# A change to a kernel

A Trainium2 kernel in raw Bass. Each change is traced through the code before it is run; then its result is given, and at the end why.

## The inputs

From the reference program:

~~~python
D_MODEL = 1024
BATCH = 1
SEQ = 256
DEPTH = 1
DEC_BATCH = 8
DEC_SEQ = 1
PAST_LEN = 256
PAGE_SIZE = 128
HEAD_DIM = 64
N_HEADS = D_MODEL // HEAD_DIM
ATTN_WIDTH = N_HEADS * HEAD_DIM
ROT_DIM = HEAD_DIM // 4
ROPE_THETA = 500000.0
MOBA_BLOCK = 256
MOBA_TOPK = 3
Q_CHUNK = 64
SSM_HEAD_DIM = 64
SSM_WIDTH = D_MODEL
SSM_HEADS = SSM_WIDTH // SSM_HEAD_DIM
SSM_GROUPS = 2
D_STATE = 128
CONV_W = 4
SSD_CHUNK = 128
CONV_DIM = SSM_WIDTH + 2 * SSM_GROUPS * D_STATE
MIX_WIDTH = ATTN_WIDTH + SSM_WIDTH
IN_COLS = 3 * ATTN_WIDTH + SSM_WIDTH + CONV_DIM + SSM_HEADS
PEER_HEADS = 8
PEER_NKEYS = 128
PEER_EXPERTS = PEER_NKEYS * PEER_NKEYS
PEER_QDIM = 256
PEER_TOPK = 16
PEER_CHUNK = 256
EPS = 1e-6
NEG_INF = -1e30
kernel_name = 'hybrid_moba_ssd_peer_step'
~~~

The reference program's inputs, by name, type and shape:

~~~text
x_prompt: float32 [1, 256, 1024]
x_sample: float32 [8, 1, 1024]
cache_k: float32 [1, 20, 128, 16, 64]
cache_v: float32 [1, 20, 128, 16, 64]
page_table: int32 [8, 2]
state_conv: float32 [1, 8, 3, 1536]
state_ssm: float32 [1, 8, 16, 64, 128]
g_mix: float32 [1, 1024]
w_in: float32 [1, 1024, 5648]
conv_w: float32 [1, 4, 1536]
conv_b: float32 [1, 1536]
dt_bias: float32 [1, 16]
a_log: float32 [1, 16]
d_skip: float32 [1, 16]
g_attn: float32 [1, 1024]
g_ssd: float32 [1, 1024]
w_out: float32 [1, 2048, 1024]
g_ffn: float32 [1, 1024]
peer_wq: float32 [1, 1024, 2048]
peer_keys: float32 [1, 8, 2, 128, 128]
peer_u: float32 [1, 16384, 1024]
peer_v: float32 [1, 16384, 1024]
g_final: float32 [1024]
~~~

## The kernel

This version passes the check below. Parts that the changes do not touch are left out, as marked.

~~~python
import math
from contextlib import ExitStack
import numpy as np
import concourse.bass as bass
from concourse import mybir
ALU = mybir.AluOpType
ACT = mybir.ActivationFunctionType
F32 = mybir.dt.float32
F32R = mybir.dt.float32r
BF16 = mybir.dt.bfloat16
U32 = mybir.dt.uint32
I32 = mybir.dt.int32
AX_X = mybir.AxisListType.X
P = 128
D = 1024
KD = D // P
TP = 256
NB = 8
NT = TP + NB
TT = TP // P
TILES = TT + 1
HD = 64
# ... lines 23 to 26 left out
ROT = HD // 4
# ... lines 28 to 30 left out
X0, Z0 = 0, CONV_CH
Q0, K0, V0 = (Z0 + KD * n for n in (1, 2, 3))
B0, C0 = X0 + KD, X0 + KD + GROUPS
PROJ = 4 * KD + CONV_CH
MIXC = 2 * KD
PH = 8
NKEY = 128
# ... lines 38 to 43 stand in the diff
NEG = -1e30
GRP = 4
NG = NKEY // GRP
PIECE = 4 * P
RAW = 8
HL = 4
NPIECE = 2 * NKEY * D // PIECE
# ... lines 51 to 53 left out
GD = 16
# ... lines 55 to 59 left out
C_ID, C_ONE, C_IOTA, C_LAST, C_ROPS, C_AM, C_CM = np.cumsum([0, P, P, P, NT, NT, 3 * P]).tolist()
# ... lines 61 to 68 left out
def constants():
# ... lines 70 to 72 left out
    half = ROT // 2
    inv = (np.float32(500000.0) ** (-np.arange(half, dtype=np.float32) / np.float32(half))).astype(np.float32)
# ... lines 75 to 77 left out
    for h in (0, HD):
# ... lines 79 to 95 left out
def build(nc, t):
    ctx = ExitStack()
    with ctx:
        def sb(name, shape, dt=F32, where=ctx):
            return where.enter_context(nc.sbuf_tensor(name, shape, dt))
        def ps(name, where, shape=(P, 512)):
            return where.enter_context(nc.psum_tensor(name, list(shape), F32))
        stage_sems = []
        def sem(name):
            stage_sems.append(nc.alloc_semaphore(name=name))
            return stage_sems[-1]
# ... lines 107 to 115 left out
        res = sb("res", [P, KD, NT])
        rffn = sb("rffn", [P, NT])
        ig = sb("ig", [P, 3, NT])
        ident = cst[:, C_ID:C_ID + P]
# ... lines 120 to 123 left out
        def chain(eng, name):
            s, n = sem(name), [0]
# ... lines 126 to 148 left out
        with ExitStack() as early:
            proj = sb("proj", [P, PROJ, NT], where=early)
# ... lines 151 to 170 left out
        with ExitStack() as early:
            ssd = sb("ssd", [P, 2 * TT * GROUPS * P + 4 * TP + 8 * P], where=early)
            bcx = sb("bcx", [P, 2, TP], where=early)
            h0 = sb("h0", [P, P], where=early)
# ... lines 175 to 207 left out
        vtok = part(att, 2 * NT, TT, P)
        sc = part(att, 2 * NT + TP, 2, 3 * P)
        pt = part(att, 2 * NT + TP + 6 * P, 2, 3 * P)
        rr = part(att, 2 * NT + TP, 4, NT)
        cb, btok = part(ssd, 0, TT, GROUPS, P), part(ssd, 4 * P, TT, GROUPS, P)
        dec, wgt, xtok = part(ssd, 8 * P, 2, TP), part(ssd, 12 * P, 2, TP), part(ssd, 16 * P, TT, P)
        eb, cs, xw = part(ssd, 18 * P, 2, P), part(ssd, 20 * P, 2, P), part(ssd, 22 * P, TT, P)
# ... lines 215 to 227 left out
        hd = [ps(f"hd{i}", st) for i in range(2)]
        swb, bcp, xbp, yb = ps("swb", st), ps("bcp", st), ps("xbp", st), ps("yb", st)
# ... lines 230 to 232 left out
        def store(eng, dst, src, n=1):
            outs[0] += n
            return eng.dma_start(dst, src).then_inc(out_done, 16)
        x_in = [sem(f"x_in{n}") for n in range(4)]
        (cst_in, par_in, wdt_in, cmx_in, sel_in, old_in, ptab_in) = map(sem, (
            "cst_in", "par_in", "wdt_in", "cmx_in", "sel_in", "old_in", "ptab_in"))
        squared, summed, var1, root1, normed, pj_copied = map(sem, ("squared", "summed", "var1", "root1", "normed", "pj_copied"))
        dt_ready, dt_a, dt_b, dt_c, dt_d, dec_in, dd_exp, te_in, te_out, acs_ready, tok_ready, tok_copied = map(sem, (
            "dt_ready", "dt_a", "dt_b", "dt_c", "dt_d", "dec_in", "dd_exp", "te_in", "te_out", "acs_ready", "tok_ready",
            "tok_copied"))
        conv_done, silu_done, convs_done, silus_done, cb_ready, cb_copied, dd_done, dds_done, xdt_done, bc_ready, bc_copied, bc_kept, bc_in = map(
            sem, ("conv_done", "silu_done", "convs_done", "silus_done", "cb_ready", "cb_copied", "dd_done", "dds_done",
                  "xdt_done", "bc_ready", "bc_copied", "bc_kept", "bc_in"))
        hs_full = [sem(f"hs_full{s}") for s in range(HS)]
        hs_out = [sem(f"hs_out{s}") for s in range(HS)]
        decayed, fed, st_done, ys_done = map(sem, ("decayed", "fed", "st_done", "ys_done"))
        acs_kept, bcx_in, x_turned, x_copied, xw_ready, d_ready, eb_ready, e_ready, w_ready, hb_ready, h0_copied, h1_done, y_ready, y_done = map(
            sem, ("acs_kept", "bcx_in", "x_turned", "x_copied", "xw_ready", "d_ready", "eb_ready", "e_ready", "w_ready", "hb_ready",
                  "h0_copied", "h1_done", "y_ready", "y_done"))
        sw_free, qk_ready, s_ready, maxed, expd, p_ready, p_turned, pt_copied, o_ready, o_copied = map(sem, (
            "sw_free", "qk_ready", "s_ready", "maxed", "expd", "p_ready", "p_turned", "pt_copied", "o_ready",
            "o_copied"))
        page_full = [sem(f"page_full{s}") for s in range(NS)]
        (page_used, picked, zeroed, q_spread, own_ready, own_copied, max6, exp6, p6_ready, sel6_in, pt6_ready, pts_ready,
         v6_ready, v6_masked, o6_ready, att_s) = map(sem, (
             "page_used", "picked", "zeroed", "q_spread", "own_ready", "own_copied", "max6", "exp6", "p6_ready", "sel6_in",
             "pt6_ready", "pts_ready", "v6_ready", "v6_masked", "o6_ready", "att_s"))
        pre_s, pre_p, pre_l = map(sem, ("pre_s", "pre_p", "pre_l"))
        sums_read, o_hi, o_lo, o_used, mix_hi, mix_lo = map(sem, (
            "sums_read", "out_hi", "out_lo", "out_used", "mix_hi", "mix_lo"))
        raw_o = ring[:].rearrange("p s k n -> p (s k n)").rearrange("p (r n) -> p r n", r=RAW)
        (z_done, gated, sq_s, sum_s, var_s, root_s, mixed_s, sq_p, sum_p, var_p, root_p, mixed_p, sq_l, sum_l, var_l, root_l,
         mixed_l, res_done) = map(sem, (
# ... lines 266 to 270 left out
        with nc.Block() as block:
            @block.sync
            def _(sp):
                for n in range(4):
                    sp.dma_start(res[:, 2 * n:2 * n + 2], t["x"][:, 2 * n:2 * n + 2]).then_inc(x_in[n], 16)
# ... lines 276 to 364 left out
            def _(pool):
                pool.wait_ge(dds_done, 1)
                pool.wait_ge(xdt_done, 1)
                for c in range(KD):
                    s, g = c % HS, c * GROUPS // KD
                    pool.wait_ge(hs_full[s], 16 * (c // HS) + 16)
                    for h in range(HALF, NB + HALF, HALF):
                        b = slice(h - HALF, h)
                        dec = nc.gpsimd.tensor_tensor(hs[:, s, b], hs[:, s, b], dds[:, c, 0, b].unsqueeze(2).broadcast_to([P, HALF, P]),
# ... lines 374 to 399 left out
            def _(pe):
                opened(pe, *ring_used)
                pe.wait_ge(cst_in, 16)
                for k in range(KD):
                    pe.wait_ge(squared, k // 2 + 1)
                    mm = nc.tensor.matmul(hd[0][:, 0:NT], ones, sq[:, k], start=(k == 0), stop=(k == KD - 1))
                mm.then_inc(summed, 1)
                pe.wait_ge(wdt_in, 16)
                for k in range(KD):
                    pe.wait_ge(normed, k + 1)
                    mm = nc.tensor.matmul(hd[1][0:NH, 0:NT], wdt[:, k], xn[:, k], start=(k == 0), stop=(k == KD - 1))
# ... lines 411 to 418 left out
                    mm.then_inc(ring_used[s], 1)
                def scores(c):
                    if c == 0:
                        pe.wait_ge(bc_copied, 1)
                    else:
                        pe.wait_ge(o_copied, 2 * c)
# ... lines 425 to 435 stand in the diff
                        for n in range(3):
# ... lines 437 to 448 stand in the diff
                    else:
                        pe.wait_ge(h1_done, c)
                    pe.wait_ge(silu_done, 5 + c)
                    for k in range(TT):
                        mm = nc.tensor.transpose(xbp[:, k * P:(k + 1) * P], proj[:, X0 + c, k * P:(k + 1) * P], ident)
                    mm.then_inc(x_turned, 1)
# ... lines 455 to 458 left out
                        mm = nc.tensor.matmul(xbp[:, TP + k * P:TP + (k + 1) * P], btok[:, k, g], xw[:, k], start=True, stop=True)
                    mm.then_inc(hb_ready, 1)
                def mixed(c):
                    if c == 0:
                        pe.wait_ge(tok_copied, 1)
                    else:
# ... lines 465 to 475 stand in the diff
                    if i == 4:
                        pe.wait_ge(acs_ready, 1)
                        for k in range(TT):
                            for j, src in enumerate((acs, dth, dtw[:, 4])):
                                at = (k * 3 + j) * NH
                                mm = nc.tensor.transpose(yb[:, at:at + NH], src[:, k * P:(k + 1) * P], cst[0:NH, C_ID:C_ID + NH])
# ... lines 482 to 488 left out
                    if i == 6:
                        pe.wait_ge(silu_done, 4)
                        for k in range(TT):
                            for g in range(GROUPS):
                                tk = slice(k * P, (k + 1) * P)
                                at = (k * GROUPS + g) * P
                                nc.tensor.matmul(bcp[:, at:at + P], proj[:, B0 + g, tk], proj[:, C0 + g, tk], start=True, stop=True)
                                mm = nc.tensor.transpose(xbp[:, at:at + P], proj[:, B0 + g, tk], ident)
# ... lines 497 to 499 left out
                        for n, at in enumerate((B0, B0 + 1, C0, C0 + 1)):
                            mm = nc.tensor.transpose(hd[0][0:NB, n * P:(n + 1) * P], proj[:, at, TP:NT], ident)
# ... lines 502 to 572 left out
                nc.tensor.matmul(hd[0][:, 0:TP], ones, sq_att[:, 0, 0:TP], start=True, stop=True).then_inc(sum_p, 1)
# ... lines 574 to 594 left out
                def late_sums():
                    pe.wait_ge(var_p, 1)
                    pe.wait_ge(pre_l, 1)
                    nc.tensor.matmul(hd[0][:, 0:NB], ones, rr[:, 3, 0:NB], start=True, stop=True).then_inc(sum_l, 1)
# ... lines 599 to 618 left out
            def _(act):
# ... lines 620 to 624 left out
                for n in range(4):
                    act.wait_ge(x_in[n], 16)
                    nc.scalar.activation(sq[:, 2 * n:2 * n + 2], res[:, 2 * n:2 * n + 2], ACT.Square).then_inc(squared, 1)
                act.wait_ge(var1, 1)
                nc.scalar.activation(rstd[:, 0], rstd[:, 0], ACT.Sqrt).then_inc(root1, 1)
                def copy(i):
                    at = CT[i] if i < CONV_CH else (Q0, K0, V0, Z0)[(i - CONV_CH) % 4] + (i - CONV_CH) // 4
                    act.wait_ge(ring_used[i % RING], i // RING + 2)
                    nc.scalar.copy(proj[:, at, :], pj[i % 2][:, 0:NT]).then_inc(pj_copied, 1)
# ... lines 634 to 637 left out
                def silu_samples(n):
                    act.wait_ge(convs_done, n + 1)
                    a, b = ((KD, CONV_CH), (0, KD))[n]
                    nc.scalar.activation(proj[:, a:b, TP:NT], cvs[:, a:b], ACT.Silu).then_inc(silus_done, 1)
                def exps(c):
                    for j in range(2):
                        act.wait_ge(maxed, 2 * c + j + 1)
                        nc.scalar.activation(sc[:, j, 0:P], sc[:, j, 0:P], ACT.Exp, bias=stat[:, j, 0:1], scale=SCALE,
                                             accum_out=stat[:, j, 2:3])
                        nc.scalar.activation(sc[:, j, P:3 * P], sc[:, j, P:3 * P], ACT.Exp, bias=stat[:, j, 1:2],
                                             scale=SCALE, accum_out=stat[:, j, 3:4]).then_inc(expd, 1)
# ... lines 649 to 656 left out
                def probs_out(c):
                    for j in range(2):
                        act.wait_ge(p_turned, 2 * c + j + 1)
                        nc.scalar.copy(pt[:, j], hd[j][:, 0:3 * P]).then_inc(pt_copied, 1)
                def attended(c):
                    for j in range(2):
                        r = slice(j * HD, (j + 1) * HD)
                        act.wait_ge(o_ready, 2 * c + j + 1)
                        nc.scalar.copy(mix[r, c, 0:TP], hd[j][r, 0:TP]).then_inc(o_copied, 1)
                copy(0)
                act.wait_ge(dt_a, 1)
                nc.scalar.activation(dtw[:, 2], dtw[:, 1], ACT.Exp, scale=-1.0).then_inc(dt_b, 1)
# ... lines 669 to 686 left out
                for i in range(6, CONV_CH):
                    copy(i)
                    silu(i - 1)
                    if i == 7:
                        act.wait_ge(bc_ready, 1)
                        nc.scalar.copy(brow.rearrange("b a n -> b (a n)"), hd[0][0:NB]).then_inc(bc_copied, 1)
                silu(CONV_CH - 1)
                silu_samples(1)
                for c in range(KD):
# ... lines 696 to 704 left out
                    nc.scalar.copy(h0[:], xbp[:, TP:TP + P]).then_inc(h0_copied, 1)
# ... lines 706 to 708 left out
                def sample_exps(b):
                    act.wait_ge(max6, b + 1)
                    nc.scalar.activation(p6[:, b], (swb, yb)[b % 2][0:NH, 0:PAST], ACT.Exp, bias=s6[:, 2, b:b + 1], scale=SCALE,
                                         accum_out=s6[:, 3, b:b + 1])
# ... lines 713 to 720 left out
                nc.scalar.activation(proj[:, Z0:Z0 + KD], proj[:, Z0:Z0 + KD], ACT.Silu).then_inc(z_done, 1)
# ... lines 722 to 725 left out
                nc.scalar.activation(sq_att[:, :, 0:TP], mix[:, 0:KD, 0:TP], ACT.Square).then_inc(sq_p, 1)
# ... lines 727 to 730 left out
                nc.scalar.activation(sq_ssd[:], mix[:, KD:MIXC], ACT.Square).then_inc(sq_s, 1)
                sample_exps(NB - 1)
                act.wait_ge(var_s, 1)
                nc.scalar.activation(rr[:, 1:3], rr[:, 1:3], ACT.Sqrt).then_inc(root_s, 1)
                act.wait_ge(var_p, 1)
                nc.scalar.activation(rr[:, 0, 0:TP], rr[:, 0, 0:TP], ACT.Sqrt).then_inc(root_p, 1)
# ... lines 737 to 753 left out
                nc.scalar.activation(sq_att[:, :, TP:NT], mix[:, 0:KD, TP:NT], ACT.Square).then_inc(sq_l, 1)
                out_high(6, 11)
                act.wait_ge(var_l, 1)
                nc.scalar.activation(rr[:, 0, TP:NT], rr[:, 0, TP:NT], ACT.Sqrt).then_inc(root_l, 1)
# ... lines 758 to 762 left out
            def _(dve):
                own = sem("c_own")
# ... lines 765 to 774 left out
                for j in range(2):
                    nc.vector.memset(pick[j * HD:(j + 1) * HD].rearrange("p c h -> p (c h)")[:, j::NH + 2], 1.0).then_inc(picked, 1)
# ... lines 777 to 843 left out
                nc.vector.tensor_copy(tokh[:].rearrange("p k j h -> p (k j h)"), yb[:, 0:TT * 3 * NH]).then_inc(tok_copied, 1)
# ... lines 845 to 859 left out
                def ssd_in(c):
                    dve.wait_ge(x_turned, c + 1)
                    nc.vector.tensor_copy(xtok[:].rearrange("p k f -> p (k f)"), xbp[:, 0:TP]).then_inc(x_copied, 1)
# ... lines 863 to 910 left out
                def rope(c, n):
# ... lines 912 to 916 left out
                    nc.vector.tensor_tensor(tmp[:, 0], proj[:, at, :], rope_c, ALU.mult).then_inc(sw_free, 1)
# ... lines 918 to 920 left out
                    nc.vector.tensor_tensor(proj[:, at, :], tmp[:, 0], tmp[:, 1], ALU.add).then_inc(qk_ready, 1)
                def masked(c):
                    at = []
                    for j in range(2):
                        dve.wait_ge(s_ready, 2 * c + j + 1)
# ... lines 926 to 940 left out
                for c in range(KD):
# ... lines 942 to 945 left out
                    if c == 0:
                        dve.wait_ge(silus_done, 2)
                        dve.wait_ge(dds_done, 1)
                        nc.vector.tensor_tensor(xdt[:], proj[:, X0:X0 + KD, TP:NT], dds[:, :, 1], ALU.mult).then_inc(xdt_done, 1)
# ... lines 950 to 990 left out
                nc.vector.tensor_tensor(mix[:, KD:MIXC], mix[:, KD:MIXC], proj[:, Z0:Z0 + KD], ALU.mult).then_inc(gated, 1)
# ... lines 992 to 1014 left out
                dve.wait_ge(pt_copied, 2 * KD)
                dve.wait_ge(o_ready, 2 * KD)
                for n, bank in enumerate((swb, yb)):
                    nc.vector.tensor_scalar(rr[:, 1 + n], bank[:, 0:NT], GROUPS / D, EPS, ALU.mult, ALU.add).then_inc(sums_read, 1)
# ... lines 1019 to 1038 left out
                for n in (2, 3):
                    mix_low(n - 1, n, lows[n], slice(0, NT)).then_inc(mix_lo, 1)
                for n in (0, 1):
                    mix_low(n + 3, n, lows[n], slice(0, TP)).then_inc(mix_lo, 1)
# ... lines 1043 to 1050 left out
                nc.vector.tensor_tensor(mix[:, 0:KD, TP:NT], part(hd[1], 0, KD, NB), o6[:], ALU.add).then_inc(att_s, 1)
# ... lines 1052 to 1054 left out
                link(nc.vector.tensor_scalar(rr[:, 0, TP:NT], hd[0][:, 0:NB], 1.0 / D, EPS, ALU.mult, ALU.add))
# ... lines 1056 to 1064 left out
                for n in (0, 1):
                    mix_low(5, n, lows[n], slice(TP, NT)).then_inc(mix_lo, 1)
                for d in range(KD):
                    i = 6 + d if d < 6 else 2 * d + 1
                    dve.wait_ge(o_used, 2 * i + 2)
                    nc.vector.tensor_tensor(res[:, d, :], res[:, d, :], out_bank[d][:, 0:NT], ALU.add).then_inc(res_done, 1)
# ... lines 1071 to 1075 left out
        LATE = NKEY - R0
        with ExitStack() as s8:
            split = sb("split", [P, 2, KD, NT], F32R, where=s8)
            acts = sb("acts", [P, NKEY, TP], where=s8)
            hl = sb("hl", [P, HL, 2, PIECE], F32R, where=s8)
            av = sb("av", [P, 2, TG, P], where=s8)
            bv = sb("bv", [P, 2, TG, BW], where=s8)
            bkey = sb("bkey", [P, BR, BW // BR + 2], where=s8)
            gtmp = sb("gtmp", [P, 2, TP], where=s8)
            warm = sb("warm", [P, 1], where=s8)
# ... lines 1086 to 1092 stand in the diff
            rows8 = part(head, 0, NB, D)
            xb, prod = part(head, NB * D, 2, D), part(head, (NB + 2) * D, D)
            gfin, y10 = part(head, (NB + 3) * D, D), part(head, (NB + 4) * D, TILES, D)
            sqd = part(head, (NB + 4 + TILES) * D, D)
            tail = acts[:, R0:NKEY].rearrange("p r n -> p (r n)")
            spot = [0]
            def view(*shape):
# ... lines 1100 to 1109 left out
            keys = view(2 * PH, NKEY)
            qst = view(RING, NT)
            scp = view(2 * PH, TT, NKEY)
            scs = view(2 * PH, NKEY)
            scs2 = view(2, NKEY)
            rest = view(TT, 2, NKEY)
# ... lines 1116 to 1130 left out
            bank = [ps(f"bank{i}", s8) for i in range(8)]
            qb, scb, tb = bank[4:8], bank[2:4], bank[4:6]
            s8b, stb = bank[0], bank[1]
            ub, rb, acc, smp = bank[0:2], bank[2:4], bank[4:8], bank[0:2]
            akey = bank[7][:, 0:P]
            sib = [part(bank[6], 0, 2, PH + 1, TOPK), part(bank[7], P, 2, PH + 1, TOPK)]
            scaled, sq8_done, sum8, var8, root8, sumt, srep_done, roott = map(sem, (
                "scaled", "sq8_done", "sum8", "var8", "root8", "sumt", "srep_done", "roott"))
            (keys_in, cleared, xn_done, x_split, sm_moved, found_done, exp8, sub8, g_done, back, turned8,
             ig_done, key_laid) = map(sem, (
                 "keys_in", "cleared", "xn_done", "x_split", "sm_moved", "found_done", "exp8", "sub8",
                 "g_done", "back", "turned8", "ig_done", "key_laid"))
            (xst_ready, xst_done, eidx_done, dot_done, gelu_s, wz_zero, wz_done, smp_done, gfin_in, acc_done, sq10, var10, root10,
             y_done, lo_dve, x_kept) = map(sem, (
                 "xst_ready", "xst_done", "eidx_done", "dot_done", "gelu_s", "wz_zero", "wz_done", "smp_done",
                 "gfin_in", "acc_done", "sq10", "var10", "root10", "y10_done", "lo_dve", "x_kept"))
            q_hi, q_lo, q_used, x_hi, pre8 = map(sem, ("q_hi", "q_lo", "q_used", "x_hi", "pre8"))
            q_copied = [sem(f"q_copied{i}") for i in range(RING)]
            sc_ready = [sem(f"sc_ready{i}") for i in range(2)]
            sc_copied = [sem(f"sc_copied{i}") for i in range(2)]
            raw_full = [sem(f"raw_full{i}") for i in range(RAW)]
            (hi_done, lo_done, used, gelu_done, g_b, g_mm, g_out, g_kept, row_done, wg_hi, wg_done) = map(sem, (
                "hi_done", "lo_done", "piece_used", "gelu_done", "g_b", "g_mm", "g_out", "g_kept", "row_done", "wg_hi", "wg_done"))
            rows_in = [sem(f"rows_in{b}") for b in range(NB)]
            x_in8 = [sem(f"x_in8{b}") for b in range(2)]
            LO_P = [r for r in range(RAW) if r not in LO_V]
            base, freed = (N_IN + N_OUT) // RING, N_IN // RING
            order = [("q", 0), ("q", 1), ("s", 0), ("q", 2), ("s", 1), ("q", 3), ("s", 2), ("s", 3)]
            with nc.Block() as block:
                @block.sync
                def _(sp):
                    sp.dma_start(keys, t["keys"]).then_inc(keys_in, 16)
                    for i in range(RING, N_Q):
# ... lines 1164 to 1187 left out
                    def v_piece(g, r):
                        return t["v_rows"][bass.ds(g * GRP + r // 2, 1)].rearrange("a p n -> p (a n)")[:, r % 2 * (D // 2):(r % 2 + 1) * (D // 2)]
# ... lines 1190 to 1204 left out
                    for b in range(NB):
# ... lines 1206 to 1209 left out
                        if b >= 2:
                            sp.wait_ge(dot_done, b - 1)
                        sp.dma_start(xb[:, b % 2], t["x_rows"][b:b + 1].broadcast_to([P, D])).then_inc(x_in8[b % 2], 16)
                        if b == 1:
                            v_stream(GS + 2, GD + 2)
                        if b >= 2:
# ... lines 1216 to 1226 stand in the diff
                    def low(piece, r):
                        pool.wait_ge(hi_done, piece + 1)
                        nc.gpsimd.tensor_tensor(hl[:, r % HL, 1], raw[:, r], hl[:, r % HL, 0].bitcast(F32),
                                                ALU.subtract).then_inc(lo_done, 1)
                    def v_lows(first, end):
                        with pool.Fori(first, end) as i:
                            for r in LO_P:
                                low(i * RAW + (N_U + r), r)
                    def gather(b, rows):
                        nc.gpsimd.indirect_dma_start(rows8[:, b], None, rows, bass.IndirectOffsetOnAxis(ap=eidx[:, b:b + 1], axis=0)
                                                     ).then_inc(rows_in[b], 16)
# ... lines 1238 to 1263 left out
                def _(pe):
# ... lines 1265 to 1322 left out
                    def up(turn, j, wait=True):
                        out = ub[j % 2][:, 0:TP]
                        if wait:
                            pe.wait_ge(gelu_done, turn * 4 + (j - 1))
# ... lines 1327 to 1345 left out
                    def down(g, p, last=False):
                        for s in range(GRP):
                            pe.wait_ge(wg_done, g * GRP + (s + 1))
                            for half in range(2):
                                r = 2 * s + half
# ... lines 1351 to 1353 left out
                                for a, m in ((0, 0), (1, 0), (0, 1)):
# ... lines 1355 to 1359 left out
                                    for k in range(TT):
                                        mm = nc.tensor.matmul(acc[2 * k + half][:], split[:, p, 2 * s + a, k * P:(k + 1) * P],
                                                              hl[:, r % HL, m], start=False, stop=False)
                                mm.then_inc(used, 1)
                    def last_chunk(p):
# ... lines 1365 to 1368 left out
                        for k in range(TT):
                            for half in range(2):
                                for a, m in ((0, 0), (1, 0), (0, 1)):
                                    mm = nc.tensor.matmul(acc[2 * k + half][:], split[:, p, 2 * s + a, k * P:(k + 1) * P],
                                                          hl[:, (2 * s + half) % HL, m], start=False, stop=(m == 1))
                                mm.then_inc(acc_done, 1)
                    def residual(out, rows, at):
                        for k in range(KD):
                            nc.tensor.matmul(out[k // 4][0:rows, k % 4 * P:(k % 4 + 1) * P], res[:, k, at:at + rows], ident,
# ... lines 1378 to 1390 stand in the diff
                    for j in range(4):
                        up(0, j, wait=j > 1)
                    with pe.Fori(1, R0 // 4) as i:
                        for j in range(4):
                            up(i, j)
                    pe.wait_ge(found_done, 4)
                    pe.wait_ge(g_done, 2)
                    pe.wait_ge(back, 16 * PH)
                    for n in range(3):
                        if n == 2:
                            pe.wait_ge(ig_done, 1)
                        for k in range(TT):
                            nc.tensor.transpose(tb[n % 2][:, k * P:(k + 1) * P],
                                                found[:, n, k, 0:PH].rearrange("p h k -> p (h k)"), ident)
# ... lines 1405 to 1412 left out
                    for k in range(TT):
                        residual(acc[2 * k:2 * k + 2], P, k * P)
# ... lines 1415 to 1422 left out
                def _(act):
# ... lines 1424 to 1430 left out
                    for k in range(KD):
                        nc.scalar.activation(sq8[:, k], res[:, k], ACT.Square).then_inc(sq8_done, 1)
# ... lines 1433 to 1438 left out
                    for i in range(N_Q // RING):
                        for kind, s in order:
                            b = s % 2
                            if kind == "q":
# ... lines 1443 to 1454 left out
                                if i == 0 and s == 1:
# ... lines 1456 to 1458 left out
                                    nc.scalar.activation(rffn[:], rffn[:], ACT.Sqrt).then_inc(root8, 1)
                                if i == N_Q // RING - 1 and s == 2:
                                    for half in range(2):
                                        act.wait_ge(xst_ready, 4 * half + 4)
                                        nc.scalar.copy(xst[:, half * (D // 2):(half + 1) * (D // 2)], smp[half][0:NB]).then_inc(xst_done, 1)
# ... lines 1464 to 1467 left out
                            else:
# ... lines 1469 to 1472 left out
                                if i == 0 and s == 0:
                                    for half in range(2):
                                        k = slice(half * KD // 2, (half + 1) * KD // 2)
                                        act.wait_ge(xn_done, half + 1)
# ... lines 1477 to 1484 left out
                    def gelu(row):
# ... lines 1486 to 1495 left out
                        ins.then_inc(gelu_done, 1)
                    def keep(m):
                        act.wait_ge(g_out, m + 1)
                        nc.scalar.copy(acts[:, R0 + m + 1:NKEY, m * TG:(m + 1) * TG].rearrange("p c t -> p t c"),
                                       rb[m % 2][:].rearrange("p (t c) -> p t c", t=TG)[:, :, R0 + m + 1:NKEY]).then_inc(g_kept, 1)
                    for row in range(NKEY):
# ... lines 1502 to 1519 left out
                    for g in range(NG):
                        for n in range(RAW):
                            piece = N_U + HL + g * RAW + n
                            if piece < NPIECE:
                                high(piece)
                            if n < GRP and g < NG - 1:
                                weighted_high(g + 1, n)
# ... lines 1527 to 1537 stand in the diff
                    act.wait_ge(sq10, 2)
                    for n, (k, half) in enumerate(((0, 0), (0, 1), (1, 0), (1, 1))):
                        act.wait_ge(acc_done, n + 1)
                        nc.scalar.activation(prod[:, 0:D // 2], acc[2 * k + half][:], ACT.Square, accum_out=ss[:, k, half:half + 1]
                                             ).then_inc(sq10, 1)
                        act.wait_ge(sq10, n + 3)
                        if half:
                            act.wait_ge(var10, k + 2)
                            nc.scalar.activation(rs10[:, k:k + 1], rs10[:, k:k + 1], ACT.Sqrt).then_inc(root10, 1)
                @block.vector
                def _(dve):
                    for k in range(KD):
                        nc.vector.tensor_scalar(xn[:, k], res[:, k], par[:, P_GFFN + k:P_GFFN + k + 1], None, ALU.mult
# ... lines 1551 to 1567 left out
                    link(nc.vector.tensor_scalar(rffn[:], s8b[:, 0:NT], 1.0 / D, EPS, ALU.mult, ALU.add))
                    nc.vector.reciprocal(rffn[:], rffn[:]).then_inc(var8, 1)
                    def split_x():
# ... lines 1571 to 1578 left out
                        for half in range(2):
                            k = slice(half * KD // 2, (half + 1) * KD // 2)
                            dve.wait_ge(xn_done, half + 1)
                            dve.wait_ge(x_hi, half + 1)
# ... lines 1583 to 1636 left out
                    for n in range(3):
                        dve.wait_ge(turned8, n + 1)
                        nc.vector.tensor_copy(ig[:, n], tb[n % 2][:, 0:NT]).then_inc(ig_done, 1)
# ... lines 1640 to 1643 left out
                    nc.vector.memset(wz[:], 0.0).then_inc(wz_zero, 1)
# ... lines 1645 to 1655 left out
                    def weigh(m):
                        dve.wait_ge(g_mm, m + 1)
                        dve.wait_ge(gelu_done, R0 + m + 1)
# ... lines 1659 to 1661 left out
                    def finish(row):
                        cut = TG * min(row - R0, NTG)
                        dve.wait_ge(gelu_done, row + 1)
# ... lines 1665 to 1685 left out
                    def dot(b):
                        dve.wait_ge(rows_in[b], 16)
                        dve.wait_ge(x_in8[b % 2], 16 * (b // 2) + 16)
                        link(nc.vector.tensor_tensor(prod, rows8[:, b], xb[:, b % 2], ALU.mult))
                        nc.vector.tensor_reduce(hdot[:, 0, b:b + 1], prod, AX_X, ALU.add).then_inc(dot_done, 1)
                        dve.wait_ge(dot_done, b + 1)
                    def norm(k, rows, n):
                        dve.wait_ge(sq10, n)
                        link(nc.vector.tensor_tensor(rs10[0:rows, k:k + 1], ss[0:rows, k, 0:1], ss[0:rows, k, 1:2], ALU.add))
                        link(nc.vector.tensor_scalar(rs10[0:rows, k:k + 1], rs10[0:rows, k:k + 1], 1.0 / D, EPS, ALU.mult, ALU.add))
                        nc.vector.reciprocal(rs10[0:rows, k:k + 1], rs10[0:rows, k:k + 1]).then_inc(var10, 1)
                    def scale(k, rows, n, out):
                        dve.wait_ge(gfin_in, 16)
                        dve.wait_ge(root10, n)
                        for half in range(2):
                            at = slice(half * (D // 2), (half + 1) * (D // 2))
                            nc.vector.scalar_tensor_tensor(out=y10[0:rows, k, at], in0=out[half][0:rows], scalar=rs10[0:rows, k:k + 1],
                                                           in1=gfin[0:rows, at], op0=ALU.mult, op1=ALU.mult).then_inc(y_done, 1)
# ... lines 1704 to 1706 left out
                    with dve.Fori(0, GD // 2) as i:
                        for p in range(2):
                            low(i * 2 + p, 0)
                            parts(i * 2 + (p + 1), 1 - p)
                            low(i * 2 + p, 1)
                    for g in range(GD, NG):
                        low(g, 0)
                        if GD <= g < GD + NB:
                            dot(g - GD)
                        if g < NG - 1:
# ... lines 1717 to 1730 stand in the diff
                    scale(1, P, 3, acc[2:4])
def kernel(**inputs):
    import concourse.bacc as _bacc
    from concourse.bass_utils import run_bass_kernel_spmd as _run
    x = {k: np.asarray(v) for k, v in inputs.items()}
    n_pool = x["cache_k"].shape[1]
# ... lines 1737 to 1742 left out
    w_mix = tiles(w_in[:, :PROJ * P]).reshape(N_IN, P, D)[turn]
    turn = [2 * d + 1 for d in range(6)] + [2 * d for d in range(6)] + [13, 12, 15, 14]
    w_out = tiles(x["w_out"][0]).reshape(KD, P, 2, D).transpose(0, 2, 1, 3).reshape(N_OUT, P, D)[turn]
    cst, sel = constants()
    par = np.zeros((P, P_ALL), np.float32)
    for at, v in ((P_GMIX, col(x["g_mix"][0])), (P_CB, col(x["conv_b"][0])), (P_DSK, col(np.repeat(x["d_skip"][0], HD))),
# ... lines 1749 to 1753 left out
    ins = {
# ... lines 1755 to 1757 left out
        "w_ring": np.concatenate([w_mix, w_out, tiles(x["peer_wq"][0]).reshape(N_Q, P, D)]),
        "keys": x["peer_keys"][0].reshape(2 * PH, NKEY, P).transpose(2, 0, 1),
# ... lines 1760 to 1762 left out
        "cache_k": x["cache_k"][0].reshape(n_pool, PAGE, KD, P).transpose(0, 3, 2, 1).reshape(n_pool, P, D),
        "cache_v": x["cache_v"][0].reshape(n_pool, PAGE, D),
        "uv": x["peer_u"][0].reshape(NKEY, P, 2, KD // 2, P).transpose(0, 2, 4, 3, 1).reshape(-1, P, PIECE),
# ... lines 1766 to 1798 left out
~~~

## The check

Each version is built for the chip and then run in the instruction-level simulator with its race detector on. The run must end, and the outputs must be finite and agree with the reference within bounds. A version can fail by a data race, a semaphore race, a deadlock, NaN or inf, wrong values, a read of memory that it has not written, or a refusal by the build. The simulator fills memory that was never written with NaN and refuses most reads of bytes that still belong to an earlier tile.

## Change 1, to the kernel above

~~~diff
--- before.py
+++ after.py
@@ -38,6 +38,8 @@
 TOPK = 16
 RING = 4
 HS, NS = 4, 6
+SIDE, SPAN = 4, 32
+NQ = NB // SIDE
 N_IN, N_OUT, N_Q = PROJ, KD * MIXC // KD, 2 * PH
 EPS = 1e-6
 SCALE = HD ** -0.5
@@ -425,11 +427,13 @@
                     pe.wait_ge(pj_copied, CONV_CH + 4 * c + 3)
                     pe.wait_ge(qk_ready, 2 * c + 2)
                     for j in range(2):
-                        r = slice(j * HD, (j + 1) * HD)
                         nc.tensor.transpose(hd[j][:, 3 * P:4 * P], proj[:, V0 + c, j * P:(j + 1) * P], ident)
-                        nc.tensor.matmul(hd[j][:, 0:P], proj[r, Q0 + c, 0:P], proj[r, K0 + c, 0:P], start=True, stop=True)
-                        nc.tensor.matmul(hd[j][:, P:3 * P], proj[r, Q0 + c, P:TP], proj[r, K0 + c, 0:TP], start=True, stop=True
-                                         ).then_inc(s_ready, 1)
+                    for q0, q1, k1, at in ((0, P, P, 0), (P, TP, TP, P)):
+                        for j in range(2):
+                            r = slice(j * HD, (j + 1) * HD)
+                            mm = nc.tensor.matmul(hd[j][:, at:at + k1], proj[r, Q0 + c, q0:q1], proj[r, K0 + c, 0:k1], start=True, stop=True)
+                            if q0:
+                                mm.then_inc(s_ready, 1)
                 def turn_probs(c):
                     for j in range(2):
                         pe.wait_ge(p_ready, 2 * c + j + 1)
@@ -437,12 +441,15 @@
                             mm = nc.tensor.transpose(hd[j][:, n * P:(n + 1) * P], sc[:, j, n * P:(n + 1) * P], ident)
                         mm.then_inc(p_turned, 1)
                 def attend(c):
-                    for j in range(2):
-                        pe.wait_ge(pt_copied, 2 * c + j + 1)
-                        nc.tensor.matmul(hd[j][:, 0:P], vtok[:, 0], pt[:, j, 0:P], start=True, stop=True)
-                        nc.tensor.matmul(hd[j][:, P:TP], vtok[:, 0], pt[:, j, P:2 * P], start=True, stop=False)
-                        nc.tensor.matmul(hd[j][:, P:TP], vtok[:, 1], pt[:, j, 2 * P:3 * P], start=False, stop=True
-                                         ).then_inc(o_ready, 1)
+                    for n, (k, at) in enumerate(((0, 0), (0, P), (1, P))):
+                        for j in range(2):
+                            r = slice(j * HD, (j + 1) * HD)
+                            if n == 0:
+                                pe.wait_ge(pt_copied, 2 * c + j + 1)
+                            mm = nc.tensor.matmul(hd[j][r, at:at + P], vtok[:, k, r], pt[:, j, n * P:(n + 1) * P],
+                                                  start=(n < 2), stop=(n != 1))
+                            if n == 2:
+                                mm.then_inc(o_ready, 1)
                 def expand(c):
                     if c == 0:
                         pe.wait_ge(cb_copied, 2 * TT)
@@ -465,11 +472,11 @@
                         pe.wait_ge(y_done, c)
                     pe.wait_ge(w_ready, c + 1)
                     pe.wait_ge(h0_copied, c + 1)
-                    for j in range(2):
-                        at = j * TP
-                        nc.tensor.matmul(yb[:, at:at + P], xtok[:, 0], wgt[:, j, 0:P], start=True, stop=True)
-                        nc.tensor.matmul(yb[:, at + P:at + TP], xtok[:, 1], wgt[:, j, P:TP], start=True, stop=False)
-                        mm = nc.tensor.matmul(yb[:, at + P:at + TP], h0[:], cs[:, j], start=False, stop=True)
+                    for n, k in enumerate((0, 1, 1)):
+                        for j in range(2):
+                            r, at = slice(j * HD, (j + 1) * HD), j * TP + k * P
+                            mm = nc.tensor.matmul(yb[r, at:at + P], h0[:, r] if n == 2 else xtok[:, k, r],
+                                                  cs[:, j] if n == 2 else wgt[:, j, k * P:(k + 1) * P], start=(n < 2), stop=(n != 1))
                     mm.then_inc(y_ready, 1)
                 for i in range(CONV_CH):
                     tile(i)
@@ -1086,7 +1093,7 @@
             xst = sb("xst", [NB, D], where=s8)
             eidx = sb("eidx", [P, NB], I32, where=s8)
             hdot = sb("hdot", [P, 2, NB], where=s8)
-            wz = sb("wz", [P, NB, NB], where=s8)
+            wz = sb("wz", [P, NB, NQ], where=s8)
             ss = sb("ss", [P, TILES, 2], where=s8)
             rs10 = sb("rs10", [P, TILES], where=s8)
             head = acts[:].rearrange("p r n -> p (r n)")
@@ -1216,11 +1223,15 @@
                             v_stream(GD + b, GD + b + 1)
                     v_stream(GD + NB, NG)
                     for n in range(2 * TT + 2):
-                        k, half = (TT, n) if n < 2 else ((n - 2) // 2, n % 2)
-                        rows = NB if k == TT else P
+                        half = n % 2
+                        cols = slice(half * (D // 2), (half + 1) * (D // 2))
                         sp.wait_ge(y_done, n + 1)
-                        store(sp, t["y_out"][k * P:k * P + rows, half * (D // 2):(half + 1) * (D // 2)],
-                              y10[0:rows, k, half * (D // 2):(half + 1) * (D // 2)])
+                        if n < 2:
+                            for j in range(SIDE):
+                                store(sp, t["y_out"][TP + j:NT:SIDE, cols], y10[j * SPAN:j * SPAN + NQ, TT, cols])
+                        else:
+                            k = (n - 2) // 2
+                            store(sp, t["y_out"][k * P:(k + 1) * P, cols], y10[:, k, cols])
                     sp.wait_ge(out_done, 16 * outs[0])
                 @block.gpsimd
                 def _(pool):
@@ -1378,13 +1389,19 @@
                                              start=(k % 4 == 0), stop=False)
                     def samples():
                         pe.wait_ge(gelu_done, NKEY)
-                        residual(smp, NB, TP)
-                        pe.wait_ge(wz_done, 1)
-                        for b in range(NB):
-                            pe.wait_ge(rows_in[b], 32)
+                        for k in range(KD):
+                            for j in range(SIDE):
+                                nc.tensor.matmul(smp[k // 4][j * SPAN:j * SPAN + NQ, k % 4 * P:(k % 4 + 1) * P], res[:, k, TP + j:NT:SIDE], ident,
+                                                 start=(k % 4 == 0), stop=False)
+                        pe.wait_ge(wz_done, 2)
+                        for q in range(NQ):
                             for half in range(2):
-                                mm = nc.tensor.matmul(smp[half][0:NB], wz[:, b], rows8[:, b, half * (D // 2):(half + 1) * (D // 2)],
-                                                      start=False, stop=(b == NB - 1))
+                                for j in range(SIDE):
+                                    b = q * SIDE + j
+                                    if half == 0:
+                                        pe.wait_ge(rows_in[b], 32)
+                                    mm = nc.tensor.matmul(smp[half][j * SPAN:j * SPAN + NQ], wz[:, b],
+                                                          rows8[:, b, half * (D // 2):(half + 1) * (D // 2)], start=False, stop=(q == NQ - 1))
                         mm.then_inc(smp_done, 1)
                     pe.wait_ge(roott, 2)
                     pe.wait_ge(xst_done, 2)
@@ -1527,11 +1544,11 @@
                         if g == GX + 1:
                             act.wait_ge(smp_done, 1)
                             for half in range(2):
-                                nc.scalar.activation(sqd[0:NB, half * (D // 2):(half + 1) * (D // 2)], smp[half][0:NB], ACT.Square,
-                                                     accum_out=ss[0:NB, TT, half:half + 1]).then_inc(sq10, 1)
+                                nc.scalar.activation(sqd[:, half * (D // 2):(half + 1) * (D // 2)], smp[half][:], ACT.Square,
+                                                     accum_out=ss[:, TT, half:half + 1]).then_inc(sq10, 1)
                         if g == GX + 2:
                             act.wait_ge(var10, 1)
-                            nc.scalar.activation(rs10[0:NB, TT:TT + 1], rs10[0:NB, TT:TT + 1], ACT.Sqrt).then_inc(root10, 1)
+                            nc.scalar.activation(rs10[:, TT:TT + 1], rs10[:, TT:TT + 1], ACT.Sqrt).then_inc(root10, 1)
                         if g == GD + NB:
                             act.wait_ge(dot_done, NB)
                             nc.scalar.activation(hdot[:, 1], hdot[:, 0], ACT.Gelu).then_inc(gelu_s, 1)
@@ -1717,14 +1734,16 @@
                             parts(g + 1, 1 - g % 2)
                         low(g, 1)
                         if g == GX + 1:
-                            norm(TT, NB, 2)
+                            norm(TT, P, 2)
                         if g == GX + 2:
-                            scale(TT, NB, 1, smp)
+                            scale(TT, P, 1, smp)
                         if g == GD + NB + 1:
                             dve.wait_ge(gelu_s, 1)
                             dve.wait_ge(wz_zero, 1)
-                            nc.vector.tensor_tensor(wz[:].rearrange("p a b -> p (a b)")[:, ::NB + 1], hdot[:, 1], ig[:, 2, TP:NT], ALU.mult
-                                                    ).then_inc(wz_done, 1)
+                            for q in range(NQ):
+                                b = slice(q * SIDE, (q + 1) * SIDE)
+                                nc.vector.tensor_tensor(wz[:, b, q], hdot[:, 1, b], ig[:, 2, TP + q * SIDE:TP + (q + 1) * SIDE], ALU.mult
+                                                        ).then_inc(wz_done, 1)
                     norm(0, P, 4)
                     scale(0, P, 2, acc[0:2])
                     norm(1, P, 6)
~~~

### Trace

1. Hunks in order.
- Constants: `SIDE, SPAN = 4, 32`, `NQ = 8 // 4 = 2`.
- `scores`: transposes first, then matmuls interleaved over `j`; `hd[0..1]`, `s_ready`.
- `attend`: outputs narrowed to `hd[j][r, ...]`, weights `vtok[:, k, r]`; `pt_copied`, `o_ready`.
- `mixed`: outputs narrowed to `yb[r, ...]`; `xtok`, `h0`, `wgt`, `cs`, `y_ready`.
- `wz` goes from [128, 8, 8] to [128, 8, 2].
- SP stores: sample rows leave in 4 DMAs per half from `y10[j*32:j*32+2, TT]`; `y_done`, `out_done`.
- `samples`: outputs to `smp[..][j*32:j*32+2]` (`bank[0:2]`); `wz_done` wait 2, `rows_in`, `smp_done`.
- ACT: Square and Sqrt widened from `0:NB` to all 128 partitions of `smp`, `sqd`, `ss`, `rs10`.
- DVE: `norm(TT, P, 2)`, `scale(TT, P, 1, smp)`; `wz` written by two instructions.

2. `scores`. Tuple (0, 128, 128, 0): `hd[j][:, 0:128]` from Q `0:128`, K `0:128`. Tuple (128, 256, 256, 128): `hd[j][:, 128:384]` from Q `128:256`, K `0:256`. Both equal the old operands. `j = 0` uses SBUF rows 0:64 and `j = 1` rows 64:128, so these are different row tiles; the Trainium skill (PSUM) forbids two row tiles in one bank at once, and each `j` keeps its own bank `hd[j]`. `if q0` increments only in the second tuple, j = 0 then j = 1. The skill's page "TensorE: Matmul & The Clock Gate" states that matmuls start and end in program order, so value 2c+1 covers all of `hd[0]` and 2c+2 all of `hd[1]`, as `dve.wait_ge(s_ready, 2 * c + j + 1)` needs. For c = 7 the count ends at 16.

3. `attend`. Issue order: n=0 (j0, j1), n=1 (j0, j1), n=2 (j0, j1). For n=0, `pe.wait_ge(pt_copied, 2c+j+1)` stands before the first write to `hd[j]`; while ACT may still read `hd[1]`, only the j=0 matmul into `hd[0]` has been issued. Per bank: columns 0:128 with start, 128:256 with start, 128:256 accumulating. Does the other head's `start=True` clear the open group? It lands in the other bank. Output 64 partitions from 0 or 64 matches 64 weight columns. The reader is `nc.scalar.copy(mix[r, c, 0:TP], hd[j][r, 0:TP])`, exactly the written partitions, after `o_ready` 2c+j+1.

4. `mixed`. Both heads share `yb`. n=0: `yb[0:64, 0:128]`, `yb[64:128, 256:384]`; n=1: `yb[0:64, 128:256]`, `yb[64:128, 384:512]`, both with start; n=2 accumulates on the n=1 regions. Does j=1's start at n=1 clear j=0's open group? A start clears the bank only on the quadrants written: 2 and 3 for j=1, 0 and 1 for j=0, so the groups are independent. All operands have K = 128, one row tile. `y_ready` sits on the last matmul. The DVE lines that read `yb` here are left out.

5. `wz`. `memset(wz[:], 0.0)` increments `wz_zero`, and the wait on it stays. q=0 writes `wz[:, 0:4, 0]`, q=1 writes `wz[:, 4:8, 1]`, disjoint elements. For b = 5, `wz[:, 5]` is [128, 2] with its weight in column 1; j = 1, so it adds to partition 33, and zero to 32. The residual `res[:, k, 257:264:4]` holds tokens 257 and 261, samples 1 and 5, on partitions 32 and 33. The mapping agrees. Two increments meet `pe.wait_ge(wz_done, 2)`.

6. `samples` accumulation. k=0: four starts into `smp[0]` columns 0:128 at partitions 0, 32, 64, 96, each clearing its own quadrant. k=1..3 overwrite columns 128:512 with cleared bits. k=4..7 do the same in `smp[1]`. The later matmuls over 512 columns accumulate on set bits. `rows_in[b] >= 32` is waited at half 0 for b = 0..3, then 4..7. Output starts 0/32/64/96 are the column positions that the tensor page allows. Written partitions: 0, 1, 32, 33, 64, 65, 96, 97.

7. Stores. `y_out[256+j:264:4]` has 2 rows against `y10[32j:32j+2, TT]`. `outs[0]` rises to include 8 + 4 stores, and `16 * outs[0]` follows it. `y_done` counts remain 2 + 4, in the DVE order sample, 0, 1.

8. The widened reads. `activation(sqd[:, ...], smp[half][:], ACT.Square, accum_out=ss[:, TT, ...])` and `scale(TT, P, 1, smp)` read 128 partitions by 512 columns of `bank[0]` and `bank[1]`. Step 6 writes 8 partitions. Who wrote the other 120 under these names?
- `ub = bank[0:2]`, `out = ub[j % 2][:, 0:TP]`: all partitions, columns 0:256 of both banks.
- `s8b = bank[0]`, read as `s8b[:, 0:NT]`: columns 0:264.
- The `xst` path reads `smp[half][0:NB]`: partitions 0:8, all 512 columns.
- `stb = bank[1]`: its writes are left out.
- `qb`, `scb`, `tb`, `rb`, `acc`, `akey`, `sib` all name banks 2 to 7.
For `bank[0]`, columns 264:512 on partitions 8:32, 34:64, 66:96 and 98:128 have no writer among the four aliases `s8b`, `ub`, `smp` and the xst use. No memset of `smp` is added by the diff. A matmul leaves the data of inactive partitions in its quadrant untouched.

9. What those bytes hold. `bank0..7` are allocated in `s8` and take all 8 banks. The first stage allocated `hd0`, `hd1`, `swb`, `bcp`, `xbp`, `yb` and `pj` in PSUM, so the new banks reuse that storage. Printed writes fill `hd[j]` across 0:512 (`hd[j][:, 3*P:4*P]` transpose and the scores), and `bcp`, `xbp` likewise. The unwritten part of `bank0` therefore belongs to an earlier tensor or was never written. The simulator refuses a read of the first kind; the second kind may be refused too, or may yield NaN in `sqd`, `ss`, `rs10` and `y10` on partitions that are not stored. In both cases the half = 0 Square reads memory this tensor has not written.

10. Side effects of the widening. `sqd` is `head` from 15·1024 to 16·1024 and `y10` from 12·1024 to 15·1024, that is `acts` rows 60..63 and 48..59. The writes now cover all partitions of the same columns, under the same waits; the readers of those rows and `GX` are left out. `ss[:, TT]` and `rs10[:, TT]` are written in full before `norm` and the Sqrt read them, through `sq10 >= 2` and `var10 >= 1`. ACT and DVE on `smp` are ordered by `root10 >= 1`.

11. Weighing. Steps 2 to 7 close on printed lines: counts, quadrants and the sample mapping hold. A build refusal of the narrow column tiles has no support in the printed lines. The read in step 8 occurs on every schedule, at `g == GX + 1`, on ACT, and is the first fault met. The forecast is a refused read of `smp[0]` bytes that `bank0` never wrote. A NaN report is the second possibility, and a pass needs a full-width write of both banks in the lines left out.

Verdict before the run: it reads memory that it has not written, or goes out of bounds (chance of passing: 17 in 100).

### Result

The version read memory that it had not written, or went out of bounds.

~~~text
RuntimeError: Attempt to read data for psum tensor bank0 (id: 9) accessed memory that's partially uninitialized
~~~

## Why change 1 failed

Another version passed the same check. Against the failing version:

~~~diff
--- before.py
+++ after.py
@@ -1158,6 +1158,7 @@
             raw_full = [sem(f"raw_full{i}") for i in range(RAW)]
             (hi_done, lo_done, used, gelu_done, g_b, g_mm, g_out, g_kept, row_done, wg_hi, wg_done) = map(sem, (
                 "hi_done", "lo_done", "piece_used", "gelu_done", "g_b", "g_mm", "g_out", "g_kept", "row_done", "wg_hi", "wg_done"))
+            smp_zero = sem("smp_zero")
             rows_in = [sem(f"rows_in{b}") for b in range(NB)]
             x_in8 = [sem(f"x_in8{b}") for b in range(2)]
             LO_P = [r for r in range(RAW) if r not in LO_V]
@@ -1388,7 +1389,7 @@
                             nc.tensor.matmul(out[k // 4][0:rows, k % 4 * P:(k % 4 + 1) * P], res[:, k, at:at + rows], ident,
                                              start=(k % 4 == 0), stop=False)
                     def samples():
-                        pe.wait_ge(gelu_done, NKEY)
+                        pe.wait_ge(smp_zero, 2)
                         for k in range(KD):
                             for j in range(SIDE):
                                 nc.tensor.matmul(smp[k // 4][j * SPAN:j * SPAN + NQ, k % 4 * P:(k % 4 + 1) * P], res[:, k, TP + j:NT:SIDE], ident,
@@ -1737,6 +1738,10 @@
                             norm(TT, P, 2)
                         if g == GX + 2:
                             scale(TT, P, 1, smp)
+                        if g == GD + NB:
+                            dve.wait_ge(gelu_done, NKEY)
+                            for bank_s in smp:
+                                nc.vector.memset(bank_s[:], 0.0).then_inc(smp_zero, 1)
                         if g == GD + NB + 1:
                             dve.wait_ge(gelu_s, 1)
                             dve.wait_ge(wz_zero, 1)
~~~

The message refuses a read of `bank0` bytes that this tensor never wrote. It names no instruction. The likely one is the Square on `smp[half][:]` at half 0, the first widened read, which covers 128 partitions by 512 columns of `smp[0] = bank[0]`.

The matmuls in `samples` write only partitions 0, 1, 32, 33, 64, 65, 96 and 97. Other printed uses reach columns 0:256 (`ub[j % 2][:, 0:TP]`), 0:264 (`s8b[:, 0:NT]`) and partitions 0:8 (`smp[half][0:NB]`). Columns 264:512 on 114 partitions have no printed writer. The Trainium skill, "PSUM — Partial Sum Buffer", states that a starting matmul clears bits, not data, and leaves inactive partitions untouched.

The full-width read also stands in the passing version. There `nc.vector.memset(bank_s[:], 0.0)` writes both banks first, after `dve.wait_ge(gelu_done, NKEY)`, and `pe.wait_ge(smp_zero, 2)` holds the matmuls behind it. Every byte read is then defined. On VectorE the memset at `GD + NB` precedes the `wz_done` writes at `GD + NB + 1`, and no cycle arises.

On a chip (not run), the printed code confines the stale values to partitions of `sqd`, `ss`, `rs10` and `y10` that `y10[j * SPAN:j * SPAN + NQ, TT, cols]` never stores. Likely only the checker objects, so for the outputs the memset merely satisfies it.

The trace in hindsight. Step 8 decided it: it listed the aliases of `bank[0]` and found columns 264:512 unwritten on 24 + 30 + 30 + 30 = 114 partitions. 

Step 8 rested partly on left-out lines: it took the read extents of `s8b` and of the `xst` path as their write extents, and the writes to `stb` are not printed. The result confirms the gap for `bank0`; `bank1` is not run to that read. Step 9 left two cases open, a refusal for bytes of an earlier tensor and NaN for bytes never written; the message shows a refusal worded as uninitialized, which settles the NaN doubt. Step 4 left the readers of `yb` open and step 10 those of `acts`; the passing version keeps those lines.

To carry over. When a change scatters matmul outputs over a few partitions of a PSUM bank and widens the reader to all 128, list every alias of that bank and check that each partition and column read has a writer under that tensor. `start=True` does not fill the rest.
